# A change to a kernel

A Trainium2 kernel in Tile. Each change is traced through the code before it is run; then its result is given, and at the end why.

## The inputs

From the reference program:

~~~python
D_MODEL = 1024
BATCH = 1
SEQ = 1024
DEPTH = 1
CHUNK = 64
PLE_DIM = 256
HG_HEADS = 4
HG_DK = 128
HG_DV = (D_MODEL // 2) // HG_HEADS
HG_WIDTH = HG_HEADS * HG_DV
ML_HEADS = 4
ML_DV = (D_MODEL // 2) // ML_HEADS
ML_DQK = ML_DV // 2
ML_WIDTH = ML_HEADS * ML_DV
MIX_WIDTH = HG_WIDTH + ML_WIDTH
CONV_K = 4
D_FF = ((8 * D_MODEL + 3 * 256 - 1) // (3 * 256)) * 256
ALPHA = float((2 * DEPTH) ** 0.25)
BETA = float((8 * DEPTH) ** -0.25)
LN_EPS = 1e-5
RMS_EPS = 1e-6
ML_I_BIAS = -2.0
ML_F_BIAS_LO = 3.0
ML_F_BIAS_HI = 6.0
PROJ_SIZES = (
    HG_HEADS * HG_DK,
    HG_HEADS * HG_DK,
    HG_WIDTH,
    HG_WIDTH,
    ML_HEADS * ML_DQK,
    ML_HEADS * ML_DQK,
    ML_WIDTH,
    ML_WIDTH,
    ML_HEADS,
    ML_HEADS,
)
PROJ_WIDTH = sum(PROJ_SIZES)
kernel_name = "hymba_hgrn2_mlstm_deepnorm_block"
_first_inputs = setup_inputs
_narrow_inputs = setup_inputs
~~~

The reference program's inputs, by name, type and shape:

~~~text
x: float32 [1, 1024, 1024]
p: float32 [1, 1, 1024, 256]
w_in: float32 [1, 1024, 3592]
b_in: float32 [1, 3592]
hg_lb_logits: float32 [2, 512]
ml_conv_w: float32 [1, 4, 512]
ml_conv_b: float32 [1, 512]
hg_norm_g: float32 [1, 512]
ml_norm_g: float32 [1, 512]
w_out: float32 [1, 1024, 1024]
ln1_g: float32 [1, 1024]
ln1_b: float32 [1, 1024]
w_ffn_gate: float32 [1, 1024, 2816]
w_ffn_up: float32 [1, 1024, 2816]
w_ffn_down: float32 [1, 2816, 1024]
ln2_g: float32 [1, 1024]
ln2_b: float32 [1, 1024]
ple_w_proj: float32 [1, 256, 1024]
ple_w_gate: float32 [1, 1024, 1024]
ple_b_gate: float32 [1, 1024]
~~~

## The kernel

This version passes the check below.

~~~python
from contextlib import ExitStack
import numpy as np
import concourse.bass as bass
import concourse.tile as tile
from concourse import mybir
from concourse._compat import with_exitstack
F32 = mybir.dt.float32
F32R = mybir.dt.float32r
U8 = mybir.dt.uint8
AF = mybir.ActivationFunctionType
OP = mybir.AluOpType
AX = mybir.AxisListType
PSUM = bass.MemoryType.PSUM
DRAM = bass.MemoryType.DRAM
P = 128
S = 1024
D = 1024
NC = 8
KT = 8
DFF = 2816
NF = DFF // P
HB = 512
EARLY = 5
KORD = (4, 5, 6, 7, 0, 1, 2, 3)
LEVELS = (1, 2, 4, 8, 16, 32, 64)
ALPHA = 2.0 ** 0.25
LN_EPS = 1e-5
RMS_EPS = 1e-6
NEG = -1e30
class Ctx:
    pass
@with_exitstack
def block_kernel(ctx, tc, a, out):
    g = Ctx()
    g.tc, g.nc, g.a, g.out = tc, tc.nc, a, out
    nc = tc.nc
    g.act, g.dve, g.pool, g.pe, g.sp = nc.scalar, nc.vector, nc.gpsimd, nc.tensor, nc.sync
    consts = ctx.enter_context(tc.tile_pool(name="consts", bufs=1))
    dram = ctx.enter_context(tc.tile_pool(name="dram", bufs=1, space=DRAM))
    xt = ctx.enter_context(tc.tile_pool(name="xt", bufs=4))
    mp = ctx.enter_context(tc.tile_pool(name="mp", bufs=16))
    g.hv_d = dram.tile([NC, P, 512], F32, name="hv_d")
    g.mv_d = dram.tile([NC, P, 512], F32, name="mv_d")
    g.mq_d = dram.tile([NC, P, 4, P], F32, name="mq_d")
    g.x1_d = dram.tile([NC, P, D], F32, name="x1_d")
    g.pp_d = dram.tile([NC, P, D], F32, name="pp_d")
    g.h_d = dram.tile([NF, P, S], F32, name="h_d")
    def const(name, p_=consts):
        t = p_.tile(list(a[name].shape), F32, name="c_" + name, bufs=1)
        g.sp.dma_start(t, a[name])
        return t
    def big(name):
        return xt.tile([P, KT, HB], F32R, tag="big", bufs=4, name=name)
    def mtile(name):
        return mp.tile([P, HB], F32, tag="m", bufs=16, name=name)
    def split(hi, lo, raw):
        g.act.copy(hi, raw)
        g.dve.tensor_sub(lo, raw, hi.bitcast(F32))
    def mm3(acc, lhs, rhs, first, last):
        (lh, ll), (rh, rl) = lhs, rhs
        g.pe.matmul(acc, lh, rh, start=first, stop=False)
        g.pe.matmul(acc, lh, rl, start=False, stop=False)
        g.pe.matmul(acc, ll, rh, start=False, stop=last)
    def weights(pool_, width, nraw, nhl):
        def wtile(src, n=1024):
            raw = pool_.tile([P, width], F32, name="wraw", bufs=nraw)
            g.sp.dma_start(raw[:, :n], src)
            hl = pool_.tile([P, 2, width], F32R, name="whl", bufs=nhl)
            hi, lo = hl[:, 0], hl[:, 1]
            split(hi[:, :n], lo[:, :n], raw[:, :n])
            return hi, lo
        return wtile
    g.const, g.big, g.mtile, g.split, g.mm3, g.weights = const, big, mtile, split, mm3, weights
    g.m8 = consts.tile([P, 8], F32)
    g.dve.memset(g.m8, -0.5)
    def ln_rows(y, p_):
        st = p_.tile([P, 2, 6], F32, name="st6")
        for s in range(2):
            g.dve.bn_stats(st[:, s], y[:, s * HB:(s + 1) * HB])
        mv = p_.tile([P, 4], F32, name="mvs")
        g.dve.bn_aggr(mv[:, 0:2], st)
        ve, rs = mv[:, 2:3], mv[:, 3:4]
        g.dve.tensor_scalar(ve, mv[:, 1:2], LN_EPS, None, op0=OP.add)
        g.pool.tensor_tensor(rs, ve, g.m8[:, :1], op=OP.pow)
        g.dve.tensor_scalar(y, y, mv[:, 0:1], rs, op0=OP.subtract, op1=OP.mult)
    g.ln_rows = ln_rows
    g.mix = {}
    g.mp = mp
    with tc.tile_pool(reuse_waits="tile", name="wp", bufs=3) as wp:
        g.wp = wp
        g.wtile = weights(wp, 1056, 2, 3)
        with ExitStack() as es:
            mixers(g, es)
        ff = ExitStack()
        g.psC = ff.enter_context(tc.tile_pool(reuse_waits="tile", name="psC", bufs=8, space=PSUM))
        g.fw = ff.enter_context(tc.tile_pool(reuse_waits="tile", name="fw", bufs=4, side="right"))
        g.fh = ff.enter_context(tc.tile_pool(reuse_waits="tile", name="fh", bufs=7, side="right"))
        g.fs = ff.enter_context(tc.tile_pool(reuse_waits="tile", name="fs", bufs=6, side="right"))
        with ExitStack() as es:
            out_proj(g, es)
    with ff:
        with ExitStack() as es:
            ffn_up(g, es)
    with ExitStack() as es:
        ffn_down(g, es)
def mixers(g, es):
    a, act, dve, pool, pe, sp = g.a, g.act, g.dve, g.pool, g.pe, g.sp
    wtile, mm3, split, mtile = g.wtile, g.mm3, g.split, g.mtile
    kc = es.enter_context(g.tc.tile_pool(reuse_waits="tile", name="kc", bufs=1))
    mx = es.enter_context(g.tc.tile_pool(reuse_waits="tile", name="mx", bufs=2))
    ps = es.enter_context(g.tc.tile_pool(reuse_waits="tile", name="psA", bufs=1, space=PSUM))
    def bank(tag, shape, name):
        return ps.tile(shape, F32, tag=tag, bufs={"ft": 2, "hg": 3, "ml": 3}[tag], name=name)
    xh, xl = [], []
    for b in range(2):
        xh.append(g.big("xh"))
        xl.append(g.big("xl"))
    warm = mx.tile([P, HB], F32, name="st", bufs=2)
    dve.memset(warm, 0.0)
    wb = bank("hg", [P, 512], "warm")
    for _ in range(2):
        pe.matmul(wb, warm[:, :P], warm, start=True, stop=True)
    gts = kc.tile([P, NC, 8], F32)
    accs = [bank(("ml", "ft", "ft", "hg", "hg", "hg", "ml", "ml")[t], [P, 512], f"tok{t}") for t in range(NC)]
    def xs(t, k):
        tt = slice((t % 4) * P, (t % 4 + 1) * P)
        return xh[t // 4][:, k, tt], xl[t // 4][:, k, tt]
    def ws(hl, k, n):
        return tuple(w[:, (k % 4) * n:(k % 4 + 1) * n] for w in hl[k // 4])
    mvg, xraw = [], []
    for k in range(KT):
        kk, q = divmod(k, 4)
        if q == 0:
            wr = g.wp.tile([P, 1056], F32, name="wraw", bufs=2)
            hl = g.wp.tile([P, 2, 1056], F32R, name="whl", bufs=3)
            mvg.append((hl[:, 0], hl[:, 1], wr))
        cs = slice(q * 264, (q + 1) * 264)
        sp.dma_start(wr[:, cs], a["wt0"][:, kk, cs])
        for b in range(2):
            raw = mtile("xraw")
            sp.dma_start(raw, a["xT"][:, k, b * HB:(b + 1) * HB])
            xraw.append(raw)
    for k in range(KT):
        kk, q = divmod(k, 4)
        cs = slice(q * 264, (q + 1) * 264)
        hi, lo, wr = mvg[kk]
        (dve.tensor_copy if k == 0 else act.copy)(hi[:, cs], wr[:, cs])
        dve.tensor_sub(lo[:, cs], wr[:, cs], hi[:, cs].bitcast(F32))
        for b in range(2):
            raw = xraw[2 * k + b]
            (dve.tensor_copy if k == 0 else act.copy)(xh[b][:, k], raw)
            dve.tensor_sub(xl[b][:, k], raw, xh[b][:, k].bitcast(F32))
        for t in range(NC):
            mm3(accs[t][:, :264], xs(t, k), ws([m[:2] for m in mvg], k, 264), k == 0, k == KT - 1)
    btok = kc.tile([P, 520], F32)
    def load_btok(off, n):
        src = a["btok"]
        sp.dma_start(btok[:, :n], bass.AP(tensor=src.tensor, offset=src.offset + off, ap=[[0, P], [1, n]]))
    load_btok(0, 520)
    fbias = g.const("fbias", kc)
    convw = g.const("convw", kc)
    convb = g.const("convb", kc)
    g.ident = ident = g.const("ident")
    causal = g.const("causal", kc)
    eye4 = g.const("eye4", kc)
    lbl = g.const("lbl", kc)
    normg = g.const("normg", kc)
    g.ln1c = g.const("ln1c")
    def stage(nm):
        return mx.tile([P, HB], F32, name="st", bufs=2)
    def put_tok(c, acc, off, n, dst, new=stage):
        vs = new("vs")
        dve.tensor_add(vs[:, :256], acc[:, :256], btok[:, off:off + 256])
        act.dma_start(dst, vs[:, 0:256])
    conv0 = wtile(a["wf"][8])
    for t in range(NC):
        dve.tensor_add(gts[:, t], accs[t][:, 256:264], btok[:, 256:264])
    for t in range(NC):
        put_tok(t, accs[t], 0, 264, g.mv_d[t, :, 0:256], mtile)
    streams = []
    def pump():
        for st in list(streams):
            if next(st, "end") == "end":
                streams.remove(st)
    def finish(st, until="end"):
        while next(st, "end") not in ("end", until):
            pass
        if until == "end" and st in streams:
            streams.remove(st)
    def tok_group(nm, off, dst, d0):
        hl = [wtile(a[nm][:, kk], 1024) for kk in range(2)]
        for t0 in range(0, NC, 2):
            acc = bank("ft", [P, 2, 256], "ft")
            for t in range(2):
                for k in range(KT):
                    mm3(acc[:, t], xs(t0 + t, k), ws(hl, k, 256), k == 0, k == KT - 1)
                if t == 0:
                    pump()
            vs = mx.tile([P, 2, 256], F32, name="st", bufs=2)
            dve.tensor_add(vs, acc, btok[:, None, off:off + 256].to_broadcast([P, 2, 256]))
            act.dma_start(dst[t0:t0 + 2, :, d0:d0 + 256].rearrange("t p n -> p t n"), vs)
            pump()
    def f_tile(i, evac, w=None):
        hi, lo = (t[:, :1024].rearrange("p (k f) -> p k f", k=KT) for t in w or wtile(a["wf"][i]))
        for b in range(2):
            acc = bank("ft", [P, 512], "ft")
            for k in range(KT):
                mm3(acc, (hi[:, k], lo[:, k]), (xh[b][:, k], xl[b][:, k]), k == 0, k == KT - 1)
                if k == 3:
                    pump()
            evac(b, acc)
            pump()
    sm = {}
    for nm in ("ab", "en", "u1", "cr", "lf", "ig"):
        sm[nm] = kc.tile([P, NC, 4], F32, name="gp_" + nm)
    z = gts[:, :, 4:8]
    ab, en, u1, cr = sm["ab"], sm["en"], sm["u1"], sm["cr"]
    dve.scalar_tensor_tensor(ab, z, -1.0, z, op0=OP.mult, op1=OP.max)
    act.activation(en, ab, AF.Exp, scale=-1.0)
    dve.tensor_scalar(u1, en, 1.0, None, op0=OP.add)
    act.activation(ab, u1, AF.Ln)
    dve.scalar_tensor_tensor(cr, u1, -1.0, en, op0=OP.add, op1=OP.subtract)
    dve.reciprocal(u1, u1)
    dve.tensor_mul(cr, cr, u1)
    dve.tensor_sub(ab, ab, cr)
    dve.scalar_tensor_tensor(sm["lf"], z, 0.0, ab, op0=OP.min, op1=OP.subtract)
    dve.tensor_copy(sm["ig"], gts[:, :, 0:4])
    nfb = kc.tile([P, 4], F32)
    dve.tensor_scalar(nfb, fbias[:, 0:4], -1.0, None, op0=OP.mult)
    lb = kc.tile([P, 4], F32)
    omlb = kc.tile([P, 4], F32)
    le = kc.tile([P, 4, 2], F32)
    lm = kc.tile([P, 4], F32)
    dve.tensor_max(lm, lbl[:, :, 0], lbl[:, :, 1])
    for r in range(2):
        dve.tensor_sub(le[:, :, r], lbl[:, :, r], lm)
    act.activation(le, le, AF.Exp)
    dve.tensor_add(lm, le[:, :, 0], le[:, :, 1])
    dve.reciprocal(lm, lm)
    dve.tensor_mul(lb, le[:, :, 0], lm)
    dve.tensor_mul(omlb, le[:, :, 1], lm)
    up = kc.tile([P, 3 + HB], F32, tag="early", name="upad")
    for j in range(4):
        def conv_evac(b, acc):
            if b == 0:
                dve.memset(up[:, 0:3], 0.0)
            else:
                dve.tensor_copy(up[:, 0:3], up[:, HB:HB + 3])
            act.activation(up[:, 3:3 + HB], acc, AF.Identity, bias=fbias[:, 8 + j:9 + j], scale=1.0)
            r = stage("st")
            dve.tensor_scalar(r, up[:, 0:HB], convw[:, j, 0:1], convb[:, j:j + 1], op0=OP.mult, op1=OP.add)
            for k in range(1, 4):
                dve.scalar_tensor_tensor(r, up[:, k:k + HB], convw[:, j, k:k + 1], r,
                                         op0=OP.mult, op1=OP.add)
            act.activation(r, r, AF.Silu)
            act.dma_start(g.mq_d[4 * b:4 * b + 4, :, j].rearrange("c p t -> p c t"),
                          r.rearrange("p (c t) -> p c t", c=4))
        f_tile(8 + j, conv_evac, None if j else conv0)
    tok_group("wt1", 264, g.mv_d, 256)
    def staged(nm, n=512):
        t = g.wp.tile([P, 1056], F32, name="wraw", bufs=2)
        sp.dma_start(t[:, :n], a[nm].rearrange("p h t -> p (h t)"))
        return t[:, :n].rearrange("p (h t) -> p h t", t=P)
    sel = kc.tile([P, 2, P], F32R)
    selr = staged("sel")
    dve.tensor_copy(sel, selr[:, 0:2])
    lhsD = [kc.tile([P, P], F32R, name=f"lhsD{i}") for i in range(2)]
    wrow = [kc.tile([P, P], F32R, name=f"wrow{i}") for i in range(2)]
    for i in range(2):
        dve.tensor_copy(lhsD[i], selr[:, 2])
        dve.tensor_copy(wrow[i], selr[:, 3])
    ind = staged("ind")
    rhsD = [kc.tile([P, 4, P], F32R, tag="early", name="rhsD")] * 2
    dve.tensor_copy(rhsD[0], ind)
    rcol = [kc.tile([64, P], F32, name=f"rcol{i}") for i in range(2)]
    for i in range(2):
        dve.memset(rcol[i], 0.0)
    lvl = kc.tile([P, 7, 256], U8)
    for l0, l1 in ((0, 4), (4, 7)):
        n = (l1 - l0) * 256
        raw = g.wp.tile([P, 1056], F32, name="wraw", bufs=2)
        rv = raw[:, :n].rearrange("p (l t) -> p l t", t=256)
        sp.dma_start(rv, a["lvl"][:, l0:l1])
        dve.tensor_copy(lvl[:, l0:l1], rv)
    ones_row = kc.tile([4, P], F32)
    dve.memset(ones_row, 1.0)
    Cst = kc.tile([P, 2, 129], F32)
    dve.memset(Cst, 0.0)
    mst = [kc.tile([4, 1], F32, name=f"mst{i}") for i in range(2)]
    dve.memset(mst[0], 0.0)
    mixT = g.mix
    for k in (4, 5, 6, 7, 0, 1, 2, 3):
        for b in range(2):
            mixT[k, b] = mtile(f"mix{k}")
    def rms(tag, views, scale_r):
        sq = mx.tile([P, 4, P], F32, name="sq", bufs=1)
        for sl, v in views:
            act.activation(sq[:, sl], v, AF.Square)
        ss = mx.tile([P, 4], F32, name="ss" + tag)
        dve.tensor_reduce(ss, sq, axis=AX.X, op=OP.add)
        if scale_r is not None:
            dve.tensor_mul(ss, ss, scale_r)
            dve.tensor_mul(ss, ss, scale_r)
        dve.tensor_scalar(ss, ss, 1.0 / P, RMS_EPS, op0=OP.mult, op1=OP.add)
        rs = mx.tile([P, 4], F32, name="rs" + tag)
        pool.tensor_tensor(rs, ss, g.m8[:, :4], op=OP.pow)
        if scale_r is not None:
            dve.tensor_mul(rs, rs, scale_r)
        on = mx.tile([P, 4, P], F32, name="on" + tag, bufs=1)
        for sl, v in views:
            n = len(range(4)[sl])
            dve.tensor_mul(on[:, sl], v, rs[:, sl][:, :, None].to_broadcast([P, n, P]))
        return on
    def mlstm(c):
        i = c % 2
        qk = mx.tile([P, 4, P], F32, name="mqk")
        sp.dma_start(qk, g.mq_d[c])
        v = mx.tile([P, 4, 129], F32, name="mv")
        sp.dma_start(v[:, :, 0:P], g.mv_d[c].rearrange("p (h d) -> p h d", h=4))
        dve.memset(v[:, :, P:P + 1], 1.0)
        pg = bank("ml", [P, 2, P], "pg")
        pe.transpose(pg[0:4, 0], sm["ig"][:, c], ident)
        pe.transpose(pg[0:4, 1], sm["lf"][:, c], ident)
        mprev, mnew = mst[i], mst[1 - i]
        def row(nm, dt=F32, bufs=1):
            return mx.tile([4, P], dt, name=nm, bufs=bufs)
        gg = row("g")
        dve.tensor_tensor_scan(gg, ones_row, pg[0:4, 1], 0.0, op0=OP.mult, op1=OP.add)
        ar = row("ar")
        dve.tensor_sub(ar, pg[0:4, 0], gg)
        M = row("M")
        dve.tensor_tensor_scan(M, ar, ar, mprev, op0=OP.max, op1=OP.max)
        dve.tensor_add(mnew, gg[:, P - 1:P], M[:, P - 1:P])
        nme = mx.tile([4, 1], F32, name="nme")
        dve.tensor_scalar(nme, M[:, P - 1:P], -1.0, None, op0=OP.mult)
        mt = row("mt")
        dve.tensor_add(mt, gg, M)
        act.activation(rcol[i][32:36], mt, AF.Exp, scale=-1.0)
        act.activation(rcol[i][0:4], ar, AF.Exp, bias=nme, scale=1.0)
        wi = row("wi")
        act.activation(wi, M, AF.Exp, bias=mprev, scale=-1.0)
        mh = row("mh", F32R)
        dve.tensor_scalar(mh, M, -1.0, None, op0=OP.mult)
        ml = row("ml")
        dve.scalar_tensor_tensor(ml, M, -1.0, mh.bitcast(F32), op0=OP.mult, op1=OP.subtract)
        eb = eye4[0:4, :, None].to_broadcast([4, 4, P])
        dve.tensor_mul(rhsD[i][0:4], mh.bitcast(F32)[:, None, :].to_broadcast([4, 4, P]), eb)
        dve.tensor_mul(rhsD[i][32:36], ml[:, None, :].to_broadcast([4, 4, P]), eb)
        ah = row("ah", F32R)
        dve.tensor_copy(ah, ar)
        dve.tensor_copy(lhsD[i][64:68], ah.bitcast(F32))
        dve.tensor_sub(lhsD[i][96:100], ar, ah.bitcast(F32))
        wh = row("wh", F32R)
        dve.tensor_copy(wh, wi)
        dve.tensor_copy(wrow[i][0:4], wh.bitcast(F32))
        dve.tensor_sub(wrow[i][32:36], wi, wh.bitcast(F32))
        yield
        yield
        yield
        pc = bank("ml", [P, 64], "pc")
        pe.transpose(pc, rcol[i], ident[0:64, 0:64])
        cols = mx.tile([P, 64], F32, name="cols")
        act.copy(cols, pc)
        pw = bank("ml", [P, 2, P], "pw")
        for p in range(2):
            pe.matmul(pw[:, p], sel[:, p], wrow[i], start=True, stop=True)
        qw = mx.tile([P, 2, P], F32, name="qw", bufs=1)
        dve.scalar_tensor_tensor(qw, qk[:, 0:2], 0.125, pw, op0=OP.mult, op1=OP.mult)
        wold = mx.tile([P, 2], F32, name="wold")
        dve.tensor_copy(wold, pw[:, :, P - 1])
        pd = bank("ml", [P, 4, P], "pd")
        pe.matmul(pd, lhsD[i], rhsD[i], start=True, stop=True)
        E = mx.tile([P, 4, P], F32, name="E")
        dve.tensor_tensor(E, pd, causal[:, None, :].to_broadcast([P, 4, P]), op=OP.min)
        act.activation(E, E, AF.Exp)
        yield
        for q in range(2):
            pr = slice(64 * q, 64 * q + 64)
            pq = bank("ml", [P, 2, P], "pq")
            for p in range(2):
                pe.matmul(pq[:, p], qk[pr, 2 + p], qk[pr, p], start=True, stop=True)
            Eq = E[:, q::2]
            dve.scalar_tensor_tensor(Eq, pq, 0.125, Eq, op0=OP.mult, op1=OP.mult)
        pk = bank("ml", [P, 2, P], "pk")
        for p in range(2):
            pe.transpose(pk[:, p], qk[:, 2 + p], ident)
        kws = mx.tile([P, 4, 64], F32, name="kws", bufs=1)
        dve.tensor_mul(kws, pk.rearrange("p a (b d) -> p (a b) d", b=2),
                       cols[:, 0:4, None].to_broadcast([P, 4, 64]))
        yield
        views = []
        den = mx.tile([P, 4], F32, name="den")
        for q in range(2):
            pr = slice(64 * q, 64 * q + 64)
            pn = bank("ml", [P, 2, 129], "pn")
            for p in range(2):
                pe.matmul(pn[:, p], E[:, 2 * p + q], v[:, 2 * p + q], start=True, stop=c == 0)
                if c:
                    pe.matmul(pn[:, p], qw[pr, p], Cst[pr, p], start=False, stop=True)
            dn = den[:, q::2]
            dve.tensor_max(dn, pn[:, :, P], cols[:, 32 + q:36:2])
            dve.scalar_tensor_tensor(dn, pn[:, :, P], -1.0, dn, op0=OP.mult, op1=OP.max)
            views.append((slice(q, 4, 2), pn[:, :, 0:P]))
        dve.reciprocal(den, den)
        if c < NC - 1:
            pst = bank("ml", [P, 2, 129], "pst")
            for h in range(4):
                pe.matmul(pst[64 * (h % 2):64 * (h % 2) + 64, h // 2], kws[:, h], v[:, h], start=True, stop=True)
            for p in range(2):
                dve.scalar_tensor_tensor(Cst[:, p], Cst[:, p], wold[:, p:p + 1], pst[:, p], op0=OP.mult, op1=OP.add)
        on = rms("m", views, den)
        yield
        yield
        pt = bank("ml", [P, 4, P], "pt")
        for h in range(4):
            pe.transpose(pt[:, h], on[:, h], ident)
        tt = slice((c % 4) * P, (c % 4 + 1) * P)
        for h in range(4):
            act.copy(mixT[4 + h, c // 4][:, tt], pt[:, h])
    def chain(*gens):
        for gen in gens:
            yield from gen
    def together(*gens):
        live = [(x, None) for x in gens]
        while live:
            live = [(x, r) for x, r in ((x, next(x, "end")) for x, _ in live) if r != "end"]
            yield "tail" if all(r == "tail" for _, r in live) else None
    ml_stream = chain(*[mlstm(c) for c in range(NC)])
    streams.append(ml_stream)
    def hf_tile(h):
        r = []
        def evac(b, acc):
            f = mx.tile([P, HB], F32, name="f")
            k = mx.tile([P, HB], F32, name="k", bufs=3)
            act.activation(f, acc, AF.Sigmoid, bias=fbias[:, h:h + 1], scale=1.0)
            act.activation(k, acc, AF.Sigmoid, bias=nfb[:, h:h + 1], scale=-1.0)
            dve.tensor_scalar(f, f, omlb[:, h:h + 1], lb[:, h:h + 1], op0=OP.mult, op1=OP.add)
            dve.tensor_scalar(k, k, omlb[:, h:h + 1], None, op0=OP.mult)
            r.append((f, k))
        f_tile(h, evac)
        return r
    def hq_tile(h):
        r = []
        def evac(b, acc):
            q = mx.tile([P, 4, 192], F32, name="q", bufs=3)
            act.activation(q[:, :, 0:P], acc.rearrange("p (c t) -> p c t", c=4), AF.Silu,
                           bias=fbias[:, 4 + h:5 + h], scale=1.0)
            r.append(q)
        f_tile(4 + h, evac)
        return r
    state = {}
    def hgrn(h, b, q, k, f):
        v = mx.tile([P, 4, P], F32, name="hv")
        sp.dma_start(v, g.hv_d[4 * b:4 * b + 4, :, h * P:(h + 1) * P].rearrange("c p d -> p c d"))
        k, f = (t.rearrange("p (c t) -> p c t", c=4) for t in (k, f))
        qq = q
        q, q1 = qq[:, :, 0:P], qq[:, :, P:192]
        def even(t):
            return t.rearrange("p c (b two) -> p c b two", two=2)[:, :, :, 0]
        def odd(t):
            return t.rearrange("p c (b two) -> p c b two", two=2)[:, :, :, 1]
        A = mx.tile([P, 4, P], F32, name="A")
        dve.tensor_mul(q1, odd(q), odd(f))
        for c0 in (0, 2):
            cc = slice(c0, c0 + 2)
            pd = bank("hg", [P, 2, 192], "sc")
            for c in range(2):
                pe.matmul(pd[:, c], k[:, c0 + c], qq[:, c0 + c], start=True, stop=True)
            dve.tensor_mul(A[:, cc], pd[:, :, 0:P], ident[:, None, :].to_broadcast([P, 2, P]))
            dve.copy_predicated(odd(A[:, cc]), lvl[:, 0, 0:P].rearrange("p (c b) -> p c b", c=2), pd[:, :, P:192])
        dve.tensor_mul(even(q), even(q), even(f))
        tot = f.rearrange("p c t -> p (c t)")
        for li, L in enumerate(LEVELS):
            n = 2 * L
            if L >= 32:
                yield
                pd = bank("hg", [P, 4, P], "sc")
                for c in range(4):
                    for s in range(0, P, n):
                        pe.matmul(pd[s:s + L, c, 0:L], k[:, c, s:s + L], q[:, c, s + L:s + n], start=True, stop=True)
                for s in range(0, P, n):
                    act.copy(A[s:s + L, :, s + L:s + n], pd[s:s + L, :, 0:L])
            elif L > 1:
                yield
                pd = bank("hg", [P, 4, P], "sc")
                for c in range(4):
                    pe.matmul(pd[:, c], k[:, c], q[:, c], start=True, stop=True)
                vw = lambda t: t.rearrange("p h (b n) -> p (h b) n", n=n)[:, :, L:n]
                dve.copy_predicated(vw(A), lvl[:, li].rearrange("p (b l) -> p b l", l=L), vw(pd))
            nb = 256 // L
            tv = tot.rearrange("p (b two) -> p b two", two=2)
            t4 = tot.rearrange("p (c b two) -> p c b two", c=4, two=2)
            kv = k.rearrange("p h (b n) -> p (h b) n", n=n)[:, :, 0:L]
            if L == 1:
                dve.tensor_mul(odd(q), q1, t4[:, :, :, 0])
            else:
                qv = q.rearrange("p h (b n) -> p h b n", n=n)[:, :, :, L:n]
                dve.tensor_mul(qv, qv, t4[:, :, :, 0:1].to_broadcast([P, 4, nb // 4, L]))
            dve.tensor_mul(kv, kv, tv[:, :, 1:2].to_broadcast([P, nb, L]))
            nt = mx.tile([P, nb], F32, name=f"tot{L}", bufs=1 if L < 64 else 2)
            dve.tensor_mul(nt, tv[:, :, 0], tv[:, :, 1])
            tot = nt
        yield
        yield
        pk = bank("hg", [P, 4, P], "pkt")
        for c in range(4):
            pe.transpose(pk[:, c], k[:, c], ident)
        kt = mx.tile([P, 4, P], F32, name="kt", bufs=1)
        act.copy(kt, pk)
        yield
        pst = bank("hg", [P, 4, P], "hst")
        for c in range(4):
            pe.matmul(pst[:, c], kt[:, c], v[:, c], start=True, stop=True)
        Sn = mx.tile([P, 4, P], F32, name="Sn", bufs=2)
        first = state.get(h)
        state[h] = Sn[:, 3]
        for c in range(4):
            prev = Sn[:, c - 1] if c else first
            if prev is None:
                dve.tensor_copy(Sn[:, c], pst[:, c])
            else:
                dve.scalar_tensor_tensor(Sn[:, c], prev, tot[:, c:c + 1], pst[:, c], op0=OP.mult, op1=OP.add)
        yield
        po = bank("hg", [P, 4, P], "po")
        for c in range(4):
            prev = Sn[:, c - 1] if c else first
            pe.matmul(po[:, c], A[:, c], v[:, c], start=True, stop=prev is None)
            if prev is not None:
                pe.matmul(po[:, c], q[:, c], prev, start=False, stop=True)
        on = rms("h", [(slice(0, 4), po)], None)
        for _ in range(5):
            yield "tail"
        pt = bank("hg", [P, 4, P], "pt")
        for c in range(4):
            pe.transpose(pt[:, c], on[:, c], ident)
        act.copy(mixT[h, b], pt.rearrange("p c t -> p (c t)"))
    head_streams = {}
    def head(h):
        fk = hf_tile(h)
        qs = hq_tile(h)
        if h:
            finish(head_streams[h - 1], 'tail')
        head_streams[h] = together(*[hgrn(h, b, qs[b], fk[b][1], fk[b][0]) for b in range(2)])
        streams.append(head_streams[h])
    load_btok(520, 512)
    def ple_proj(s):
        pw = wtile(a["wpp"][s])
        for b in range(2):
            ph, pl = (t[:, :1024].rearrange("p (k t) -> p k t", k=2) for t in wtile(a["pT"][b]))
            for t in range(4):
                tt = slice(t * P, (t + 1) * P)
                pp = bank("ft", [P, 512], "pp")
                for k in range(2):
                    ks = slice(k * HB, (k + 1) * HB)
                    mm3(pp, (ph[:, k, tt], pl[:, k, tt]), tuple(w[:, ks] for w in pw), k == 0, k == 1)
                r = stage("ppo")
                act.copy(r, pp)
                act.dma_start(g.pp_d[4 * b + t, :, s * HB:(s + 1) * HB], r)
                if t % 2:
                    pump()
    tok_group("wt2", 0, g.hv_d, 0)
    head(0)
    tok_group("wt3", 256, g.hv_d, 256)
    head(1)
    ple_proj(0)
    head(2)
    ple_proj(1)
    head(3)
    for j in (4, 5, 6, 7, 0, 1, 2, 3):
        finish(ml_stream if j >= 4 else head_streams[j])
        def gate_evac(b, acc):
            r = stage("st")
            act.activation(r, acc, AF.Silu if j < 4 else AF.Sigmoid, bias=fbias[:, 12 + j:13 + j], scale=1.0)
            m = mixT[j, b]
            dve.scalar_tensor_tensor(m, m, normg[:, j:j + 1], r, op0=OP.mult, op1=OP.mult)
        f_tile(12 + j, gate_evac)
def out_proj(g, es):
    a, act, dve, pool, pe, sp = g.a, g.act, g.dve, g.pool, g.pe, g.sp
    wtile, mm3, split = g.wtile, g.mm3, g.split
    lnp = es.enter_context(g.tc.tile_pool(reuse_waits="tile", name="lnp", bufs=2))
    ps = g.psC
    g.x1T = {}
    def acc_bank(name):
        return ps.tile([P, 512], F32, tag="q", bufs=8, name=name)
    mixhl = []
    for b in range(2):
        mixhl.append((g.big("mixh"), g.big("mixl")))
        for k in KORD:
            split(mixhl[b][0][:, k], mixhl[b][1][:, k], g.mix[k, b])
    first_half = ffn_tools(g, acc_bank)[-1]
    def wo(b, s):
        mh, ml = mixhl[b]
        accs = [acc_bank(f"wo{t}") for t in range(4)]
        for i, k in enumerate(KORD):
            if i % 2 == 0:
                hi, lo = wtile(a["wo"][s, k // 2])
            ks = slice((k % 2) * HB, (k % 2 + 1) * HB)
            for t in range(4):
                tt = slice(t * P, (t + 1) * P)
                mm3(accs[t], (mh[:, k, tt], ml[:, k, tt]), (hi[:, ks], lo[:, ks]), i == 0, i == KT - 1)
        if (b, s) == (1, 1):
            g.early = [first_half(f) for f in range(2)]
        return accs
    def add_up(ys, s, accs):
        for t in range(4):
            hs = slice(s * HB, (s + 1) * HB)
            dve.scalar_tensor_tensor(ys[t][:, hs], ys[t][:, hs], ALPHA, accs[t], op0=OP.mult, op1=OP.add)
    def rows(b):
        ys = [lnp.tile([P, D], F32, name="y", bufs=4) for _ in range(4)]
        for t in range(4):
            act.dma_start(ys[t], a["x"][(4 * b + t) * P:(4 * b + t + 1) * P])
        return ys
    def transposed(b, ys):
        for k in range(KT):
            pt = ps.tile([P, 4, P], F32, tag="q", bufs=8, name="pt")
            for t in range(4):
                pe.transpose(pt[:, t], ys[t][:, k * P:(k + 1) * P], g.ident)
            g.x1T[k, b] = g.mtile(f"x1T{k}")
            act.activation(g.x1T[k, b], pt.rearrange("p c t -> p (c t)"), AF.Identity,
                           bias=g.ln1c[:, 1, k:k + 1], scale=g.ln1c[:, 0, k:k + 1])
        for t in range(4):
            act.dma_start(g.x1_d[4 * b + t], ys[t])
    y0 = rows(0)
    for s in range(2):
        add_up(y0, s, wo(0, s))
    for t in range(4):
        g.ln_rows(y0[t], lnp)
    accs = wo(1, 0)
    transposed(0, y0)
    y1 = rows(1)
    add_up(y1, 0, accs)
    g.XA = x_combo(g, g.big("XA"), [(0, 0)], dve, g.mtile)
    g.XB = x_combo(g, g.big("XB"), [(0, 0), ((4, 0), OP.add)], dve, g.mtile)
    add_up(y1, 1, wo(1, 1))
    for t in range(4):
        g.ln_rows(y1[t], lnp)
    transposed(1, y1)
    g.early += [first_half(f) for f in range(2, EARLY)]
def x_combo(g, t, terms, eng, tmp):
    for k in range(4):
        k0, b0 = terms[0]
        raw = g.x1T[k0 + k, b0]
        if len(terms) > 1:
            (k1, b1), op = terms[1]
            raw = tmp("xs")
            eng.tensor_tensor(raw, g.x1T[k0 + k, b0], g.x1T[k1 + k, b1], op=op)
        g.split(t[:, k], t[:, 4 + k], raw)
    return t
def ffn_tools(g, bank):
    act, dve, fw = g.act, g.dve, g.fw
    def summed(name):
        return fw.tile([P, HB], F32, tag="ws", bufs=3, name=name)
    def product(name, wa, wb, op, xc):
        raw = wa
        if wb is not None:
            raw = summed("wsum")
            dve.tensor_tensor(raw, wa, wb, op=op)
        hl = g.fh.tile([P, 2, 4, P], F32R, name="fhl", bufs=7)
        hi, lo = hl[:, 0], hl[:, 1]
        g.split(hi.rearrange("p k f -> p (k f)"), lo.rearrange("p k f -> p (k f)"), raw)
        acc = bank(name)
        for k in range(4):
            g.mm3(acc, (hi[:, k], lo[:, k]), (xc[:, k], xc[:, 4 + k]), k == 0, k == 3)
        return acc
    def keep(acc, name):
        t = g.fs.tile([P, HB], F32, tag="S", bufs=6, name=name)
        act.copy(t, acc)
        return t
    def load(nm, f):
        t = fw.tile([P, 1024], F32, tag="wraw", bufs=4, name=nm)
        g.sp.dma_start(t, g.a[nm][f])
        return t
    def first_half(f, U=None):
        U = load("wu", f) if U is None else U
        u0, u1 = U[:, 0:HB], U[:, HB:]
        s3 = keep(product("m3", u0, u1, OP.subtract, g.XA), "s3")
        m5 = product("m5", u1, None, None, g.XB)
        return s3, m5
    return summed, product, keep, load, first_half
def ffn_up(g, es):
    act, dve, pool = g.act, g.dve, g.pool
    cb = es.enter_context(g.tc.tile_pool(reuse_waits="tile", name="cb", bufs=3))
    ADD, SUB = OP.add, OP.subtract
    bank = lambda name: g.psC.tile([P, HB], F32, tag="q", bufs=8, name=name)
    summed, product, keep, load, first_half = ffn_tools(g, bank)
    def cbt(name):
        return cb.tile([P, KT, HB], F32R, tag="cb", bufs=3, name=name)
    def h_rows(f, b):
        if b == 0 and f < len(g.h0):
            return g.h0[f]
        hr = g.mtile("hr")
        g.sp.dma_start(hr, g.h_d[f, :, b * HB:(b + 1) * HB])
        return hr
    def rtile(name):
        return g.mp.tile([P, HB], F32R, tag="m", bufs=16, name=name)
    g.h0 = []
    g.h_rows = h_rows
    t = g.x1T
    made = {}
    def in_place(eng, dst, other, op):
        for k in range(4):
            d = t[dst[0] + k, dst[1]]
            eng.tensor_tensor(d, d, t[other[0] + k, other[1]], op=op)
    def xd():
        return x_combo(g, g.big("XD"), [(0, 1), ((4, 1), ADD)], dve, summed)
    def xc():
        return x_combo(g, g.big("XC"), [(4, 1)], dve, summed)
    def xf():
        in_place(dve, (0, 1), (0, 0), SUB)
        return x_combo(g, cbt("XF"), [(0, 1)], dve, summed)
    def xe():
        in_place(pool, (0, 0), (4, 1), ADD)
        return x_combo(g, cbt("XE"), [(0, 0)], dve, summed)
    def xg():
        return x_combo(g, cbt("XG"), [(4, 0)], dve, summed)
    in_place(pool, (4, 0), (4, 1), SUB)
    make = {"XD": xd, "XC": xc, "XE": xe, "XF": xf, "XG": xg}
    def X(name):
        if name not in made:
            made[name] = make[name]()
        return made[name]
    for f in range(NF):
        if f == NF - 1:
            g.h0 = [h_rows(j, 0) for j in range(3)]
        G = load("wg", f)
        g0, g1 = G[:, 0:HB], G[:, HB:]
        U = load("wu", f)
        u0, u1 = U[:, 0:HB], U[:, HB:]
        s3, m5 = g.early[f] if f < EARLY else first_half(f, U)
        c12 = g.mtile("c12")
        dve.tensor_add(c12, m5, s3)
        s2 = keep(product("m2", g0, None, None, X("XD")), "s2")
        d = g.mtile("d")
        pool.tensor_sub(d, s3, s2)
        m4 = product("m4", g1, g0, SUB, X("XC"))
        c21 = g.mtile("c21")
        dve.tensor_add(c21, m4, s2)
        sil1 = g.mtile("sil1")
        act.activation(sil1, c21, AF.Silu)
        if f == NF - 1:
            g.hl0 = [(rtile("hh"), rtile("hl")) for _ in range(2)]
            for (hi, lo), hr in zip(g.hl0, g.h0):
                g.split(hi, lo, hr)
        m6 = product("m6", g0, u0, ADD, X("XF"))
        s1 = keep(product("m1", g0, u1, ADD, X("XE")), "s1")
        pool.tensor_add(d, d, s1)
        w = g.mtile("w")
        pool.tensor_sub(w, c21, c12)
        dve.tensor_add(w, w, d)
        h1 = g.mtile("h1")
        dve.tensor_add(h1, m6, d)
        dve.tensor_mul(h1, h1, sil1)
        act.dma_start(g.h_d[f, :, HB:], h1)
        m7 = product("m7", g1, u1, ADD, X("XG"))
        sil0 = g.mtile("sil0")
        dve.tensor_add(sil0, m7, w)
        act.activation(sil0, sil0, AF.Silu)
        dve.tensor_mul(sil0, sil0, c12)
        act.dma_start(g.h_d[f, :, 0:HB], sil0)
def ffn_down(g, es):
    a, act, dve, pool, pe, sp = g.a, g.act, g.dve, g.pool, g.pe, g.sp
    mm3, split = g.mm3, g.split
    yp = es.enter_context(g.tc.tile_pool(reuse_waits="tile", name="yp", bufs=1))
    xb = es.enter_context(g.tc.tile_pool(reuse_waits="tile", name="xb", bufs=2))
    wd = es.enter_context(g.tc.tile_pool(reuse_waits="tile", name="wd", bufs=2, side="right"))
    fp = es.enter_context(g.tc.tile_pool(reuse_waits="tile", name="fp", bufs=3, side="right"))
    ps = es.enter_context(g.tc.tile_pool(reuse_waits="tile", name="psD", bufs=1, space=PSUM))
    def big2(name):
        return xb.tile([P, KT, HB], F32R, tag="big2", bufs=2, name=name)
    def wtile(src, new=g.big):
        raw = wd.tile([P, 2, 1024], F32, name="wraw", bufs=2)
        sp.dma_start(raw, src)
        hl = new("whl").rearrange("p a b -> p (a b)").rearrange("p (q x n) -> p q x n", q=2, x=2)
        for q in range(2):
            split(hl[:, q, 0], hl[:, q, 1], raw[:, q])
        return hl
    def acc_bank(name):
        return ps.tile([P, 512], F32, tag="q", bufs=8, name=name)
    def row(nm):
        t = yp.tile([P, D], F32, tag="row", bufs=4, name=nm)
        sp.dma_start(t, bass.AP(tensor=a[nm].tensor, offset=a[nm].offset, ap=[[0, P], [1, D]]))
        return t
    rw = {}
    def residual(b):
        if b == 0:
            for n in ("ln1g", "ln1b", "ln2g", "ln2b"):
                rw[n] = row(n)
            for n in ("ln1g", "ln1b"):
                dve.tensor_scalar(rw[n], rw[n], ALPHA, None, op0=OP.mult)
        ys = [yp.tile([P, D], F32, name="y", bufs=8) for _ in range(4)]
        for t in range(4):
            act.dma_start(ys[t], g.x1_d[4 * b + t])
            dve.tensor_mul(ys[t], ys[t], rw["ln1g"])
            dve.tensor_add(ys[t], ys[t], rw["ln1b"])
        return ys
    def down(b, hook):
        accs = [[acc_bank(f"dn{t}{s}") for s in range(2)] for t in range(4)]
        for f in range(NF):
            if f % 2 == 0:
                w = wtile(a["wd"][f // 2])
            hr = g.h_rows(f, b)
            if b == 0 and f < len(g.hl0):
                hl = g.hl0[f]
            else:
                t2 = fp.tile([P, 2, HB], F32R, name="hhl", bufs=3)
                hl = (t2[:, 0], t2[:, 1])
                split(*hl, hr)
            if f in hook:
                hook[f]()
            for t in range(4):
                tt = slice(t * P, (t + 1) * P)
                for s in range(2):
                    ss = slice(s * HB, (s + 1) * HB)
                    mm3(accs[t][s], (hl[0][:, tt], hl[1][:, tt]), (w[:, f % 2, 0, ss], w[:, f % 2, 1, ss]),
                        f == 0, f == NF - 1)
        return accs
    def add_up(ys, accs, t, s):
        ss = slice(s * HB, (s + 1) * HB)
        dve.tensor_add(ys[t][:, ss], ys[t][:, ss], accs[t][s])
    def norm(ys):
        for t in range(4):
            g.ln_rows(ys[t], yp)
            dve.tensor_mul(ys[t], ys[t], rw["ln2g"])
            dve.tensor_add(ys[t], ys[t], rw["ln2b"])
    def transposed(ys, x2, k):
        pt = ps.tile([P, 4, P], F32, tag="q", bufs=8, name="pt")
        for t in range(4):
            pe.transpose(pt[:, t], ys[t][:, k * P:(k + 1) * P], g.ident)
        split(x2[0][:, k], x2[1][:, k], pt.rearrange("p c t -> p (c t)"))
    def gate_mm(acc, x2, t, k, w, cs=slice(0, HB)):
        tt = slice(t * P, (t + 1) * P)
        n = slice((k % 2) * HB + cs.start, (k % 2) * HB + cs.stop)
        q = (k // 2) % 2
        mm3(acc, (x2[0][:, k, tt], x2[1][:, k, tt]), (w[:, q, 0, n], w[:, q, 1, n]), k == 0, k == KT - 1)
    def emit(b, s, t, ys, acc, cs=slice(0, HB)):
        ss = slice(s * HB + cs.start, s * HB + cs.stop)
        n = cs.stop - cs.start
        pp = g.mtile("pp")[:, :n]
        sp.dma_start(pp, g.pp_d[4 * b + t, :, ss])
        zg = g.mtile("zg")[:, :n]
        dve.tensor_add(zg, acc, rw["pleb"][:, ss])
        act.activation(zg, zg, AF.Sigmoid)
        dve.tensor_mul(zg, zg, pp)
        dve.tensor_add(zg, zg, ys[t][:, ss])
        act.dma_start(g.out[(4 * b + t) * P:(4 * b + t + 1) * P, ss], zg)
    def ple(b, s, ys, x2, hook):
        accs = [acc_bank(f"pg{t}") for t in range(4)]
        for k in range(KT):
            if k % 4 == 0:
                w = wtile(a["wpg"][s, k // 4])
            if k in hook:
                hook[k]()
            for t in range(4):
                gate_mm(accs[t], x2, t, k, w)
        for t in range(4):
            emit(b, s, t, ys, accs[t])
    def ple_by_token(b, s, ys, x2):
        w = [wtile(a["wpg"][s, kk], big2) for kk in range(2)]
        for t, c0, c1 in ((0, 0, HB), (1, 0, HB), (2, 0, HB), (3, 0, HB // 2), (3, HB // 2, HB)):
            acc = acc_bank(f"pg{t}")[:, :c1 - c0]
            for k in range(KT):
                gate_mm(acc, x2, t, k, w[k // 4], slice(c0, c1))
            emit(b, s, t, ys, acc, slice(c0, c1))
    y = {}
    accs = down(0, {6: lambda: y.update({0: residual(0)})})
    for t in range(4):
        for s in range(2):
            add_up(y[0], accs, t, s)
    accs = down(1, {2: lambda: norm(y[0]), 8: lambda: y.update({1: residual(1)})})
    rw["pleb"] = row("pleb")
    x20 = [big2("x2h"), big2("x2l")]
    for t in range(4):
        for s in range(2):
            add_up(y[1], accs, t, s)
            transposed(y[0], x20, 2 * t + s)
    ple(0, 0, y[0], x20, {4: lambda: norm(y[1])})
    x21 = [g.big("x2h"), g.big("x2l")]
    ple(0, 1, y[0], x20, {6: lambda: [transposed(y[1], x21, k) for k in range(KT)]})
    ple(1, 0, y[1], x21, {})
    ple_by_token(1, 1, y[1], x21)
def _layout(inputs):
    i = {k: np.asarray(v) for k, v in inputs.items()}
    c = np.ascontiguousarray
    w = i["w_in"][0]
    bi = i["b_in"][0]
    HQ, HF, HV, HG, MQ, MK, MV, MO, GT = 0, 512, 1024, 1536, 2048, 2304, 2560, 3072, 3584
    cols = [HF + 128 * h for h in range(4)] + [HQ + 128 * h for h in range(4)]
    cols += [MQ, MQ + 128, MK, MK + 128]
    cols += [HG + 128 * h for h in range(4)] + [MO + 128 * h for h in range(4)]
    def ftile(m, c0):
        return m[:, c0:c0 + P].reshape(-1, P, P).transpose(1, 0, 2).reshape(P, -1)
    def tokw(m):
        n = m.shape[1]
        return c(m.reshape(2, 4, P, n).transpose(2, 0, 1, 3).reshape(P, 2, 4 * n))
    def halves(m):
        kk = m.shape[0] // 256
        return c(m.reshape(kk, 2, P, 2, HB).transpose(3, 0, 2, 1, 4).reshape(2, kk, P, 2 * HB))
    toks = [np.concatenate([w[:, MV:MV + 256], w[:, GT:GT + 8]], 1)]
    toks += [w[:, o:o + 256] for o in (MV + 256, HV, HV + 256)]
    r = {}
    r["x"] = i["x"][0]
    r["xT"] = c(i["x"][0].T.reshape(KT, P, S).transpose(1, 0, 2))
    r["pT"] = c(i["p"][0, 0].T.reshape(2, P, 2, HB).transpose(2, 1, 0, 3).reshape(2, P, 2 * HB))
    r["wf"] = c(np.stack([ftile(w, k) for k in cols]))
    for n, t in enumerate(toks):
        r[f"wt{n}"] = tokw(t)
    r["btok"] = c(np.concatenate([bi[MV:MV + 256], bi[GT:GT + 8], bi[MV + 256:MV + 512], bi[HV:HV + 512]]))
    r["fbias"] = c(np.stack([bi[k:k + P] for k in cols], 1))
    r["lbl"] = c(i["hg_lb_logits"].reshape(2, 4, P).transpose(2, 1, 0))
    r["convw"] = c(i["ml_conv_w"][0].reshape(4, 4, P).transpose(2, 1, 0))
    r["convb"] = c(i["ml_conv_b"][0].reshape(4, P).T)
    r["normg"] = c(np.concatenate([i["hg_norm_g"][0].reshape(4, P), i["ml_norm_g"][0].reshape(4, P)]).T)
    r["ln1c"] = c(np.stack([i["ln1_g"][0].reshape(KT, P).T, i["ln1_b"][0].reshape(KT, P).T], 1))
    r["wo"] = halves(i["w_out"][0])
    r["wg"] = c(np.stack([ftile(i["w_ffn_gate"][0], f * P) for f in range(NF)]))
    r["wu"] = c(np.stack([ftile(i["w_ffn_up"][0], f * P) for f in range(NF)]))
    r["wd"] = c(i["w_ffn_down"][0].reshape(NF // 2, 2, P, D).transpose(0, 2, 1, 3))
    r["wpp"] = halves(i["ple_w_proj"][0])[:, 0]
    r["wpg"] = c(halves(i["ple_w_gate"][0]).reshape(2, 2, 2, P, D).transpose(0, 1, 3, 2, 4))
    for nm, k in (("ln1g", "ln1_g"), ("ln1b", "ln1_b"), ("ln2g", "ln2_g"), ("ln2b", "ln2_b"), ("pleb", "ple_b_gate")):
        r[nm] = c(i[k][0])
    return r
def _shape_constants():
    r = {}
    r["ident"] = np.eye(P, dtype=np.float32)
    s = np.arange(P)
    lvl = np.zeros((P, 7, 4, 64), np.float32)
    for li, L in enumerate(LEVELS):
        tsec = s[(s // L) % 2 == 1]
        m = (s[:, None] // (2 * L) == tsec[None] // (2 * L)) & ((s[:, None] // L) % 2 == 0)
        lvl[:, li] = m[:, None, :]
    r["lvl"] = lvl.reshape(P, 7, 256)
    r["causal"] = np.where(s[:, None] <= s[None], 0.0, NEG).astype(np.float32)
    eye4 = np.zeros((P, 4), np.float32)
    eye4[:4] = np.eye(4)
    r["eye4"] = eye4
    sel = np.zeros((P, 4, P), np.float32)
    for p in range(2):
        for q in range(2):
            for base in (0, 32):
                sel[base + 2 * p + q, p, 64 * q:64 * q + 64] = 1.0
    sel[0:4, 2] = 1.0
    sel[32:36, 2] = 1.0
    r["sel"] = sel
    ind = np.zeros((P, 4, P), np.float32)
    for h in range(4):
        ind[64 + h, h] = 1.0
        ind[96 + h, h] = 1.0
    r["ind"] = ind
    return r
def kernel(**inputs):
    import concourse.bacc as bacc
    from concourse.bass_utils import run_bass_kernel_spmd as run
    nc = bacc.Bacc("TRN2", target_bir_lowering=False, num_devices=1)
    arrays = {**_layout(inputs), **_shape_constants()}
    args = {}
    feed = {}
    for name, v in arrays.items():
        v = np.ascontiguousarray(v)
        feed["in_" + name] = v
        args[name] = nc.dram_tensor("in_" + name, v.shape, mybir.dt.from_np(v.dtype), kind="ExternalInput").ap()
    out = nc.dram_tensor("out_0", (S, D), F32, kind="ExternalOutput").ap()
    with tile.TileContext(nc) as tc:
        block_kernel(tc, args, out)
    r = run(nc, [feed], core_ids=[0])
    return r.results[0]["out_0"].reshape(1, S, D)
~~~

## The check

Each version is built for the chip and then run in the instruction-level simulator with its race detector on. The run must end, and the outputs must be finite and agree with the reference within bounds. A version can fail by a data race, a semaphore race, a deadlock, NaN or inf, wrong values, a read of memory that it has not written, or a refusal by the build. The simulator fills memory that was never written with NaN and refuses most reads of bytes that still belong to an earlier tile. Tile gives a tile its slot at its first write; tiles of one tag take their slots in the order in which the code first writes them, while other ready work may be reordered; a deadlock over slots is found when the kernel is built.

## Change 1, to the kernel above

~~~diff
--- before.py
+++ after.py
@@ -20,6 +20,8 @@
 DFF = 2816
 NF = DFF // P
 HB = 512
+VW = P + 2
+BK = 32
 EARLY = 5
 KORD = (4, 5, 6, 7, 0, 1, 2, 3)
 LEVELS = (1, 2, 4, 8, 16, 32, 64)
@@ -282,9 +284,11 @@
         rv = raw[:, :n].rearrange("p (l t) -> p l t", t=256)
         sp.dma_start(rv, a["lvl"][:, l0:l1])
         dve.tensor_copy(lvl[:, l0:l1], rv)
+    eye8 = kc.tile([P, P], U8)
+    dve.tensor_copy(eye8, ident)
     ones_row = kc.tile([4, P], F32)
     dve.memset(ones_row, 1.0)
-    Cst = kc.tile([P, 2, 129], F32)
+    Cst = kc.tile([P, 2, VW], F32)
     dve.memset(Cst, 0.0)
     mst = [kc.tile([4, 1], F32, name=f"mst{i}") for i in range(2)]
     dve.memset(mst[0], 0.0)
@@ -315,9 +319,9 @@
         i = c % 2
         qk = mx.tile([P, 4, P], F32, name="mqk")
         sp.dma_start(qk, g.mq_d[c])
-        v = mx.tile([P, 4, 129], F32, name="mv")
+        v = mx.tile([P, 4, VW], F32, name="mv")
         sp.dma_start(v[:, :, 0:P], g.mv_d[c].rearrange("p (h d) -> p h d", h=4))
-        dve.memset(v[:, :, P:P + 1], 1.0)
+        dve.memset(v[:, :, P:VW], 1.0)
         pg = bank("ml", [P, 2, P], "pg")
         pe.transpose(pg[0:4, 0], sm["ig"][:, c], ident)
         pe.transpose(pg[0:4, 1], sm["lf"][:, c], ident)
@@ -392,7 +396,7 @@
         den = mx.tile([P, 4], F32, name="den")
         for q in range(2):
             pr = slice(64 * q, 64 * q + 64)
-            pn = bank("ml", [P, 2, 129], "pn")
+            pn = bank("ml", [P, 2, VW], "pn")
             for p in range(2):
                 pe.matmul(pn[:, p], E[:, 2 * p + q], v[:, 2 * p + q], start=True, stop=c == 0)
                 if c:
@@ -403,7 +407,7 @@
             views.append((slice(q, 4, 2), pn[:, :, 0:P]))
         dve.reciprocal(den, den)
         if c < NC - 1:
-            pst = bank("ml", [P, 2, 129], "pst")
+            pst = bank("ml", [P, 2, VW], "pst")
             for h in range(4):
                 pe.matmul(pst[64 * (h % 2):64 * (h % 2) + 64, h // 2], kws[:, h], v[:, h], start=True, stop=True)
             for p in range(2):
@@ -460,14 +464,20 @@
         def odd(t):
             return t.rearrange("p c (b two) -> p c b two", two=2)[:, :, :, 1]
         A = mx.tile([P, 4, P], F32, name="A")
+        pool.memset(A, 0.0)
         dve.tensor_mul(q1, odd(q), odd(f))
-        for c0 in (0, 2):
-            cc = slice(c0, c0 + 2)
-            pd = bank("hg", [P, 2, 192], "sc")
-            for c in range(2):
-                pe.matmul(pd[:, c], k[:, c0 + c], qq[:, c0 + c], start=True, stop=True)
-            dve.tensor_mul(A[:, cc], pd[:, :, 0:P], ident[:, None, :].to_broadcast([P, 2, P]))
-            dve.copy_predicated(odd(A[:, cc]), lvl[:, 0, 0:P].rearrange("p (c b) -> p c b", c=2), pd[:, :, P:192])
+        def blocks(dst, rhs, n):
+            for c in range(4):
+                for j in range(P // BK):
+                    s = slice(j * BK, (j + 1) * BK)
+                    r = slice(j * n, (j + 1) * n)
+                    pe.matmul(dst[s, c, r], k[:, c, s], rhs[:, c, r], start=True, stop=True)
+        pd = bank("hg", [P, 4, P], "sc")
+        blocks(pd, q, BK)
+        p1 = bank("hg", [P, 4, 64], "sc1")
+        blocks(p1, q1, BK // 2)
+        dve.copy_predicated(A, eye8[:, None, :].to_broadcast([P, 4, P]), pd)
+        dve.copy_predicated(odd(A), lvl[:, 0].rearrange("p (c b) -> p c b", c=4), p1)
         dve.tensor_mul(even(q), even(q), even(f))
         tot = f.rearrange("p c t -> p (c t)")
         for li, L in enumerate(LEVELS):
@@ -483,8 +493,7 @@
             elif L > 1:
                 yield
                 pd = bank("hg", [P, 4, P], "sc")
-                for c in range(4):
-                    pe.matmul(pd[:, c], k[:, c], q[:, c], start=True, stop=True)
+                blocks(pd, q, BK)
                 vw = lambda t: t.rearrange("p h (b n) -> p (h b) n", n=n)[:, :, L:n]
                 dve.copy_predicated(vw(A), lvl[:, li].rearrange("p (b l) -> p b l", l=L), vw(pd))
             nb = 256 // L
~~~

### Trace

1. The hunks, in order.
- Constants `VW = 130`, `BK = 32`.
- New `eye8` `[P, P]` U8 in pool `kc`, copied from `ident` on VectorE.
- `Cst` widens from 129 to 130 columns.
- `v` ("mv") widens to `[P, 4, 130]`; the memset covers `P:VW`.
- `pn` and `pst` (tag "ml") widen to `[P, 2, 130]`.
- `hgrn` prologue: `pool.memset(A, 0.0)`; two `[P, 2, 192]` banks give way to `pd` `[P, 4, 128]` and `p1` `[P, 4, 64]` (tag "hg"), filled by `blocks`; two `copy_predicated` into `A`; the `tensor_mul` by `ident` goes.
- Levels 2, 4, 8, 16: four full matmuls give way to `blocks(pd, q, BK)`.

2. The widening. Is column 129 written before it is read? In `v` the DMA writes 0:128 and the memset writes 128:130. `dve.memset(Cst, 0.0)` covers the whole tile. `pn` takes 2 × 130 × 4 = 1040 bytes, inside a 2048-byte bank. Each `pn[:, p]` matmul writes 130 columns on 128 partitions. `pst` gets h = 0..3 at partitions 0:64 and 64:128 of slices 0 and 1, so `pst[:, p]` is whole when the `Cst` update reads it. The readers `pn[:, :, P]` and `pn[:, :, 0:P]` see the same numbers as before; column 129 repeats column 128 and reaches no output.

3. Space and `eye8`. Before padding, growth per partition is 128 bytes for `eye8`, 8 for `Cst`, 16 × 2 for `v`; the total for the pools is not formed here. `eye8` is written once, after `ident` is loaded, and before `head(0)` creates any `hgrn`. The values 0.0 and 1.0 convert to U8 exactly.

4. `pool.memset(A, 0.0)`. `A` is in SBUF, so GpSimd may write it. It is now the first write of the tile, and Tile orders the later VectorE writes after it. Its GpSimd neighbours are the `pow` instructions in `rms`. "A" has two slots. Head h's two tiles are first written after `finish(head_streams[h - 1], 'tail')`, by which point the `po` matmuls that last read the old `A` tiles have been traced. The `pow` of head h−1 is traced before the memset too, so no cycle forms.

5. `blocks(pd, q, 32)`, run for c = 0:
- j = 0: out `pd[0:32, 0, 0:32]`, lhsT `k[:, 0, 0:32]`, rhs `q[:, 0, 0:32]`.
- j = 1: out `pd[32:64, 0, 32:64]`.
- j = 3: out `pd[96:128, 0, 96:128]`.

The last trip, c = 3, j = 3, writes fp32 columns 480:512 of the bank. Start partitions are 0, 32, 64, 96, which the Trainium skill, "TensorE: Matmul & The Clock Gate", gives as the allowed column tile positions; it also measures a 4×4 packing. Its warning that quadrant 3 is unsupported belongs to a table of bus selection. That leaves a residual risk of refusal at start 96, which is new in this kernel. The contraction spans all 128 partitions, so there is one row tile only. Every matmul has `start=True, stop=True`; clearing bits leaves data in place and nothing accumulates.

6. What is written. Per chunk c, four 32×32 blocks are written: 4096 of 16384 elements. In `p1`, with n = 16, the outputs are `p1[0:32, c, 0:16]` up to `p1[96:128, c, 48:64]`: again one quarter. No memset covers either bank.

7. Are the selected values right? The `eye8` mask picks s = t, inside block s // 32. Level 0 picks even s with odd column t = s + 1, which is column b = s / 2 of `p1`. For s = 34, b = 17, in 16:32, block j = 1. `lvl[:, 0]` is 4 × 64 columns, matching `c=4`. For L = 16, n = 32, the mask needs s // 32 = t // 32; smaller L nest inside that. Entries of `A` that no mask or `act.copy` reaches are 0 from the memset, as they were from the product with `ident`. The selected arithmetic is unchanged.

8. What is read. `dve.copy_predicated(A, eye8[...], pd)` names all of `pd` as its input: 128 partitions × 512 columns. The mask decides what lands in `A`; the operand pattern is not narrowed by it. On partition 0, chunk 0, columns 32:128 were not written under this tile. On partition 127, columns 0:96 were not written. The same holds for `p1` and for `vw(pd)`: at L = 2, partition 0 is read at columns 34:36, 38:40 and on.

9. Whose bytes are those? Tag "hg" has three banks. They were used by `warm` (512 columns) and by `tok3`, `tok4`, `tok5`, which write `[:, :264]` on all partitions. The first `pd` of `hgrn(0, 0, ...)` therefore lands on a bank whose columns 32:128 on partition 0 were last written by an earlier tile. The removed code had no such gap: `pd[:, c]` was written over all 128 × 192 elements before any read. The L ≥ 32 branch writes partial blocks, but `act.copy` reads exactly `pd[s:s + L, :, 0:L]`. The partial `pg` tile is read only on partitions 0:4. So this is a new kind of access, and the check refuses most reads of bytes that still belong to an earlier tile. How the simulator counts masked-out elements is not printed; the operand as written covers them.

10. Remaining places. The operands of `copy_predicated` are one PSUM input and an SBUF mask; mask and output start at partition 0. The mask is a zero-stride broadcast `[P, 4, 128]`, matching `A` and `pd` in shape. The Trainium skill does not say whether a broadcast mask is allowed, so a refusal remains possible. Slots: `pd` and `p1` are each read before the next yield, two of three banks, as many as the removed loop took. The removed block held no manual waits. `even(q)` and `odd(q)` are overwritten after the matmuls that read them are traced, and Tile orders that. No NaN reaches `A`, since only written elements are selected.

11. Weighing. A build refusal would come first, from the broadcast mask or the start at partition 96, but no printed rule forbids either. The read in step 8 happens on every schedule, at the first `copy_predicated` of head 0, half 0, before any output is produced. A pass needs the simulator to ignore masked-out source elements. The forecast is a refused read of PSUM bytes in `pd` that still belong to an earlier tile.

Verdict before the run: it reads memory that it has not written, or goes out of bounds (chance of passing: 14 in 100).

### Result

The version read memory that it had not written, or went out of bounds.

~~~text
RuntimeError: Attempt to read data for psum tensor sc_1675 (id: 54) accessed memory that's potentially conflicting with
  - tok3_99 (line 115, id: 5)
~~~

## Trying a fix

Steps 8 and 9 found it: sc_1675 is a `pd` of tag "sc", tok3_99 the `tok3` whose bytes lie between its blocks. A repair must define all of `dst`; filling it inside `blocks` also covers `p1` and the levels, keeping the full-width reads.

~~~diff
--- before.py
+++ after.py
@@ -468,4 +468,5 @@
         dve.tensor_mul(q1, odd(q), odd(f))
         def blocks(dst, rhs, n):
+            dve.memset(dst, 0.0)
             for c in range(4):
                 for j in range(P // BK):
~~~

The memset covers every column of `pd` and `p1` before the matmuls, whose `start=True` clears bits and leaves the zeros between blocks. No tile or slot is added, so space is unchanged; VectorE becomes the first writer, five more instructions per `hgrn` pass on each bank order, with Tile ordering them before TensorE. A fault hidden behind the first read, such as the broadcast mask, remains the main risk. Chance of passing: 84 in 100.

The patched version passed the check.

The pass confirms that filling `dst` closes the refused read; the patched version was not run on a chip. The patch only quiets the check: the masks never select the added zeros, so no value in `A` changes. Each `blocks` call's matmuls now wait for a VectorE write. Two corrections: "of tag "sc"": "sc" is the name, the tag is "hg"; "five more instructions": it is six, for `pd`, `p1` and levels 2, 4, 8, 16. Nor must a repair define all of `dst`: readers narrowed to the written blocks, as in the L ≥ 32 branch, would not cover the old bytes. The need for the last five was not tested alone.

## Why change 1 failed

The rule comes from the check and the message: most reads whose operand covers bytes that still belong to an earlier tile are refused, this `copy_predicated` among them, mask or no mask. Before the change, the full matmul into `pd[:, c]` covered the operand.

Likely only the checker objects: the masks select written elements only, and the Trainium skill, "PSUM — Partial Sum Buffer", states that unwritten bytes keep old data and stay readable.

The trace in hindsight. Steps 6, 8 and 9 decided it: one quarter of `pd` written, the whole tile named as input, and the bank last held by an earlier tile of tag "hg".

Step 9 left open how the simulator counts masked-out elements; the result shows that the operand as written is checked. The run reached the simulator, so the build accepted both the matmul output starting at partition 96 (step 5) and the broadcast mask (step 10). The further gaps of step 8, in `p1` and `vw(pd)`, were not reported by the failing run; in the patched version the memset inside `blocks` fills them too.

To carry over. When the writes into a tile are cut down to a part of it, compare the elements written with the whole operand of every reader of that tile. A mask on `copy_predicated` does not narrow the read that the simulator checks.
